# A change to a kernel

A Trainium2 kernel in Tile. Each change is traced through the code before it is run; then its result is given, and at the end why.

## The inputs

From the reference program:

~~~python
D_MODEL = 1024
BATCH = 1
SEQ = 256
DEPTH = 2
RWKV_HEADS = 8
RWKV_HEAD_DIM = 64
RWKV_DIM = RWKV_HEADS * RWKV_HEAD_DIM
DECAY_LORA = 64
AAA_LORA = 64
GATE_LORA = 128
RWKV_GN_EPS = 64e-5
MLA_HEADS = 8
QK_NOPE_DIM = 64
QK_ROPE_DIM = 32
V_HEAD_DIM = 64
Q_LORA_RANK = 256
KV_LORA_RANK = 128
MLA_DIM = MLA_HEADS * V_HEAD_DIM
ROPE_THETA = 10000.0
Q_BLOCK = 128
ATTN_SCALE = 1.0 / math.sqrt(QK_NOPE_DIM + QK_ROPE_DIM)
S5_DIM = 512
S5_GROUP = 16
S5_GROUPS = S5_DIM // S5_GROUP
S5_STATE = 64
S5_DT_MIN = 1e-3
S5_DT_MAX = 1e-1
N_BRANCHES = 3
D_FF = ((8 * D_MODEL + 3 * 256 - 1) // (3 * 256)) * 256
LN_EPS = 1e-5
RMS_EPS = 1e-6
DEEPNORM_ALPHA = (2.0 * DEPTH) ** 0.25
DEEPNORM_BETA = (8.0 * DEPTH) ** -0.25
RWKV_COLS = 3 * RWKV_DIM + DECAY_LORA + AAA_LORA + GATE_LORA
MLA_COLS = Q_LORA_RANK + KV_LORA_RANK + QK_ROPE_DIM
S5_COLS = S5_DIM
GATE_COLS = N_BRANCHES * D_MODEL
IN_COLS = RWKV_COLS + MLA_COLS + S5_COLS + GATE_COLS
~~~

The reference program's inputs, by name, type and shape:

~~~text
x: float32 [1, 256, 1024]
w_in: float32 [2, 1024, 5792]
rwkv_mu: float32 [2, 1792]
rwkv_w0: float32 [2, 512]
rwkv_w2: float32 [2, 64, 512]
rwkv_a0: float32 [2, 512]
rwkv_a2: float32 [2, 64, 512]
rwkv_g2: float32 [2, 128, 512]
rwkv_k_k: float32 [2, 512]
rwkv_k_a: float32 [2, 512]
rwkv_r_k: float32 [2, 8, 64]
rwkv_gn_g: float32 [2, 512]
rwkv_gn_b: float32 [2, 512]
rwkv_out: float32 [2, 512, 1024]
mla_q_norm: float32 [2, 256]
mla_q_up: float32 [2, 256, 768]
mla_kv_norm: float32 [2, 128]
mla_kv_up: float32 [2, 128, 1024]
mla_out: float32 [2, 512, 1024]
s5_lambda_re: float32 [2, 32, 64]
s5_lambda_im: float32 [2, 32, 64]
s5_log_step: float32 [2, 32]
s5_b_re: float32 [2, 32, 64, 16]
s5_b_im: float32 [2, 32, 64, 16]
s5_c_re: float32 [2, 32, 16, 64]
s5_c_im: float32 [2, 32, 16, 64]
s5_d: float32 [2, 512]
s5_glu: float32 [2, 512, 2048]
gate_b: float32 [2, 3, 1024]
w_out: float32 [2, 1024, 1024]
ln1_g: float32 [2, 1024]
ln1_b: float32 [2, 1024]
ffn_w1: float32 [2, 1024, 2816]
ffn_w3: float32 [2, 1024, 2816]
ffn_w2: float32 [2, 2816, 1024]
ln2_g: float32 [2, 1024]
ln2_b: float32 [2, 1024]
~~~

## The kernel

This version passes the check below. Parts that the changes do not touch are left out, as marked.

~~~python
import math
from contextlib import ExitStack
import concourse.bass as bass
import concourse.tile as tile
from concourse import mybir
from concourse._compat import with_exitstack
F32 = mybir.dt.float32
F32R = mybir.dt.float32r
I32 = mybir.dt.int32
AF = mybir.ActivationFunctionType
ALU = mybir.AluOpType
AX = mybir.AxisListType
PSUM = bass.MemoryType.PSUM
T = 256
D = 1024
L = 2
NF = 22
WRAW, WHI, AHEAD = 3, 4, 4
# ... lines 19 to 25 stand in the diff
]
ORDER2 = [
    "U K Q p0 V a0 b0 s0 a1 b1 p1 s1 i0 G0 a2 p2 l1 s2 p3 a3 l0 j0 v0 n0 s3 l2 b2 b3 l3 o3 i1 j1 v1 y0 C n1 h0 y1 h3 o1 h2 o0 X h1 f3 o2 E0 E1 E2 f0 E3 f1 f2",
    "U K Q p0 V a0 s0 a1 b0 p1 s1 i0 p2 l0 a2 b1 s2 l2 p3 b2 j0 v0 a3 s3 i1 n0 y0 l1 b3 j1 l3 v1 C h0 n1 y1 o3 X o2 E0 o0 o1 h2 E1 f0 h1 f1 h3 f3 f2 E2 E3",
]
TAB_AT = (7, 12, 17)
CPE = "SSSSSSSSSSSVSSVSSVVSVSSSSSSVVV"
# ... lines 33 to 40 stand in the diff
CH = 1024
ALPHA = (2.0 * L) ** 0.25
LN_EPS = 1e-5
# ... lines 44 to 51 stand in the diff
_o = 0
for _n, _w in (("mu", 14), ("w0", 4), ("a0", 4), ("kk", 4), ("ka", 4), ("rk", 4), ("gng", 4), ("gnb", 4),
               ("qn", 2), ("kvn", 1), ("d", 4), ("gb", 24)):
    A_COLS[_n] = (_o, _w)
    _o += _w
NA = _o
# ... lines 58 to 64 stand in the diff
PIECES = {"S": 2, "m": 4, "r": 2, "G": 2, "U": 1, "Q": 1, "l": 2, "o": 3, "h": 2, "f": 1}
LAT = 832
PART = {"b": "a", "y": "n", "j": "i", "w": "t", "K": "U", "Q": "U", "V": "U"}
def lat_at(l):
    n = 0
    for t in ORDER1[l].split():
        if t[0] == "m":
            return n
        n += PIECES.get(t[0], 0)
@with_exitstack
def trunk(ctx: ExitStack, tc: tile.TileContext, xT, xtok, ws, spA, spB, spC, sp5, lnv, cst, out, dbg=None,
# ... lines 76 to 83 stand in the diff
    per = ctx.enter_context(tc.tile_pool(name="per", bufs=1))
    wp = ctx.enter_context(tc.tile_pool(name="wp", bufs=2))
    dr = ctx.enter_context(tc.tile_pool(name="dr", bufs=1, space=bass.MemoryType.DRAM))
    pmm = ctx.enter_context(tc.tile_pool(name="pmm", bufs=3, space=PSUM))
    pmx = ctx.enter_context(tc.tile_pool(name="pmx", bufs=2, space=PSUM))
    def dump(name, ap):
        if name in dbg:
            SY.dma_start(out=dbg[name], in_=ap)
    def mmps():
        return pmm.tile([128, 512], F32, tag="mm", name="mm")
    def mxps(k):
        return pmx.tile([128, 512], F32, tag="p" + k, name="p" + k, bufs=1 if k == "c" else 2)
    def cp(k, out, in_):
        {"S": S.copy, "V": V.tensor_copy, "G": G.tensor_copy}[CPE[k]](out=out, in_=in_)
    def v2(ap, n):
        return ap.rearrange("p (a b) -> p a b", a=n)
    def bc(ap, shape):
        return ap.to_broadcast(shape)
    N5 = 16 * L
    s5 = per.tile([128, 3 * N5], F32, name="s5")
    c = per.tile([128, NC_], F32, name="c")
    halfpi = per.tile([128, 1], F32, name="halfpi")
    V.memset(halfpi, math.pi / 2)
    def C(n):
        o, w = C_COLS[n]
        return c[:, o:o + w]
    ident, blk = C("ident"), C("blk")
    ones = per.tile([128, 128], F32, name="ones")
    G.memset(ones, 1.0)
    def keep_warm(n):
        ps = mxps("b")
        for _ in range(n):
            PE.matmul(ps[:, 0:128], lhsT=ones, rhs=ones, start=True, stop=True)
    keep_warm(WARM)
    def IND(i):
        return C("ind")[:, 8 * i:8 * i + 8]
    wq = []
    state = {"next": 0}
    nchunks = CHUNKS_PER_LAYER * layers
    early = {}
    gate = []
    lat_chunks = [l * CHUNKS_PER_LAYER + lat_at(l) + i for l in range(layers) for i in range(4)]
    def w_load(i, hi, lo):
        w = LAT if i in lat_chunks else CH
        raw = wp.tile([128, CH], F32, tag="raw", name="raw", bufs=WRAW)
        for s in (slice(0, w // 2), slice(w // 2, w)) if i == 0 else (slice(0, w),):
            SY.dma_start(out=raw[:, s], in_=ws[i, :, s])
            S.copy(out=hi[:, s], in_=raw[:, s])
            if i == 0:
                V.tensor_tensor(out=lo[:, s], in0=raw[:, s], in1=hi[:, s].bitcast(F32), op=ALU.subtract)
        if i == 0:
            return
        if gate:
            V.tensor_copy(out=lo[:, 0:1], in_=gate.pop())
        n, j = divmod(i, CHUNKS_PER_LAYER)
        m = w * int(GS[24 * n + j // 3]) // 8 if j < 72 else w
        V.tensor_tensor(out=lo[:, 0:m], in0=raw[:, 0:m], in1=hi[:, 0:m].bitcast(F32), op=ALU.subtract)
        if m < w:
            G.tensor_tensor(out=lo[:, m:w], in0=raw[:, m:w], in1=hi[:, m:w].bitcast(F32), op=ALU.subtract)
    def w_early(pool, i):
        w = LAT if i in lat_chunks else CH
        early[i] = t = pool.tile([128, w], F32R, name=f"eh{i}"), pool.tile([128, w], F32R, name=f"el{i}")
        w_load(i, *t)
    def w_prefetch():
# ... lines 148 to 151 left out
        if i not in early:
            hi = wp.tile([128, CH], F32R, tag="whi", name="whi", bufs=WHI)
            lo = wp.tile([128, CH], F32R, tag="wlo", name="wlo", bufs=WHI)
            w_load(i, hi, lo)
            wq.append((hi, lo))
        else:
            wq.append(early[i])
    def w_next(ahead=AHEAD):
        while sum(w not in early.values() for w in wq) < ahead:
            if state["next"] >= nchunks:
                break
            w_prefetch()
        return wq.pop(0)
    def mm3(ps, w, x, first, last):
        (wh, wl), (xh, xl) = w, x
        PE.matmul(ps, lhsT=wh, rhs=xh, start=first, stop=False)
        PE.matmul(ps, lhsT=wh, rhs=xl, start=False, stop=False)
        PE.matmul(ps, lhsT=wl, rhs=xh, start=False, stop=last)
    def split(pool, src, shape, tag):
        hi = pool.tile(shape, F32R, tag=tag + "h", name=tag + "h")
        lo = pool.tile(shape, F32R, tag=tag + "l", name=tag + "l")
        S.copy(out=hi, in_=src)
        V.tensor_tensor(out=lo, in0=src, in1=hi.bitcast(F32), op=ALU.subtract)
        return hi, lo
    def proj(w, off, x, nk, ps):
        for k in range(nk):
            s = slice(off + 128 * k, off + 128 * (k + 1))
            mm3(ps, (w[0][:, s], w[1][:, s]), (x[0][:, k, :], x[1][:, k, :]), k == 0, k == nk - 1)
    def proj_pair(x, nk=8):
        ps = mmps()
# ... lines 182 to 206 stand in the diff
    X = (xh, xl)
    with tc.tile_pool(name="xin", bufs=1) as q:
        xr = q.tile([128, 8, T], F32, name="xr")
        for i in range(4):
            s = slice(2 * i, 2 * i + 2)
            (S if i % 2 else SY).dma_start(out=xr[:, s], in_=xT[:, s])
            if i == 0:
                w_prefetch()
        S.copy(out=halfpi, in_=halfpi)
        SY.dma_start(out=s5, in_=sp5)
        w_prefetch()
        w_prefetch()
        SY.dma_start(out=c, in_=cst)
        for i in range(4):
            s = slice(2 * i, 2 * i + 2)
            S.copy(out=xh[:, s], in_=xr[:, s])
            V.tensor_tensor(out=xl[:, s], in0=xr[:, s], in1=xh[:, s].bitcast(F32), op=ALU.subtract)
    x_dram = xtok
    mark("s5scal")
    s5m = per.tile([128, N5], F32, name="s5m")
    s5c = per.tile([128, N5], F32, name="s5c")
    s5s = per.tile([128, N5], F32, name="s5s")
    s5fr = per.tile([128, N5], F32, name="s5fr")
    s5fi = per.tile([128, N5], F32, name="s5fi")
    with tc.tile_pool(name="s5set", bufs=1) as q:
        def t5(n, dt=F32):
            return q.tile([128, N5], dt, name="t5" + n, tag="t5" + n)
        MAGIC = 12582912.0
        def exp_acc(dst, src):
            xc, n, r, pl = t5("xc"), t5("n"), t5("r"), t5("pl")
            ni = t5("ni", I32)
# ... lines 238 to 244 left out
            co = [1.0 / math.factorial(k) for k in range(9)]
# ... lines 246 to 254 left out
        V.tensor_scalar(out=lre, in0=s5[:, 0:N5], scalar1=-1e-4, scalar2=None, op0=ALU.min)
        exp_acc(step, s5[:, 2 * N5:3 * N5])
        V.tensor_tensor(out=tt, in0=lre, in1=step, op=ALU.mult)
        exp_acc(s5m, tt)
        V.tensor_tensor(out=ang, in0=lim, in1=step, op=ALU.mult)
        V.tensor_scalar(out=n, in0=ang, scalar1=1.0 / (2 * math.pi), scalar2=MAGIC, op0=ALU.mult, op1=ALU.add)
        V.tensor_scalar(out=n, in0=n, scalar1=MAGIC, scalar2=None, op0=ALU.subtract)
        V.scalar_tensor_tensor(out=h, in0=n, scalar=-6.28125, in1=ang, op0=ALU.mult, op1=ALU.add)
        V.scalar_tensor_tensor(out=h, in0=n, scalar=-1.9350051879882812e-3, in1=h, op0=ALU.mult, op1=ALU.add)
        V.scalar_tensor_tensor(out=h, in0=n, scalar=-3.0199159819567529e-7, in1=h, op0=ALU.mult, op1=ALU.add)
        V.tensor_scalar(out=h, in0=h, scalar1=0.5, scalar2=1.5707963, op0=ALU.mult, op1=ALU.min)
        V.tensor_scalar(out=h, in0=h, scalar1=-1.5707963, scalar2=None, op0=ALU.max)
        S.activation(out=sh, in_=h, func=AF.Sin)
        S.activation(out=ch, in_=h, func=AF.Sin, bias=halfpi)
        V.scalar_tensor_tensor(out=cm1, in0=sh, scalar=-2.0, in1=sh, op0=ALU.mult, op1=ALU.mult)
        V.tensor_scalar(out=s5c, in0=cm1, scalar1=1.0, scalar2=None, op0=ALU.add)
        V.scalar_tensor_tensor(out=s5s, in0=sh, scalar=2.0, in1=ch, op0=ALU.mult, op1=ALU.mult)
        V.tensor_scalar(out=mm1, in0=s5m, scalar1=-1.0, scalar2=None, op0=ALU.add)
        V.tensor_tensor(out=nre, in0=mm1, in1=s5c, op=ALU.mult)
        V.tensor_tensor(out=nre, in0=nre, in1=cm1, op=ALU.add)
        V.tensor_tensor(out=lbi, in0=s5m, in1=s5s, op=ALU.mult)
        V.tensor_tensor(out=den, in0=lre, in1=lre, op=ALU.mult)
        V.tensor_tensor(out=tt, in0=lim, in1=lim, op=ALU.mult)
        V.tensor_tensor(out=den, in0=den, in1=tt, op=ALU.add)
        V.reciprocal(out=den, in_=den)
        V.tensor_tensor(out=s5fr, in0=nre, in1=lre, op=ALU.mult)
        V.tensor_tensor(out=tt, in0=lbi, in1=lim, op=ALU.mult)
        V.tensor_tensor(out=s5fr, in0=s5fr, in1=tt, op=ALU.add)
        V.tensor_tensor(out=s5fr, in0=s5fr, in1=den, op=ALU.mult)
        V.tensor_tensor(out=s5fi, in0=lbi, in1=lre, op=ALU.mult)
        V.tensor_tensor(out=tt, in0=nre, in1=lim, op=ALU.mult)
        V.tensor_tensor(out=s5fi, in0=s5fi, in1=tt, op=ALU.subtract)
        V.tensor_tensor(out=s5fi, in0=s5fi, in1=den, op=ALU.mult)
# ... lines 288 to 290 left out
    def step(tok, run, gens):
# ... lines 292 to 297 left out
        if g is not None:
            gens[key] = g
            next(g)
    def s5_tables(l, tab, tmp, G, E):
# ... lines 302 to 306 left out
        lr, li, cc, ss = (tmp.tile([128, 16], F32, name=n, tag=n) for n in ("lr", "li", "cc", "sst"))
# ... lines 308 to 313 left out
        G.tensor_tensor(out=m2, in0=pm, in1=pm, op=ALU.mult)
        G.tensor_tensor(out=lr, in0=pm, in1=pcs, op=ALU.mult)
        G.tensor_tensor(out=li, in0=pm, in1=pss, op=ALU.mult)
        G.tensor_tensor(out=cc, in0=pcs, in1=pcs, op=ALU.mult)
        G.tensor_tensor(out=ss, in0=pss, in1=pss, op=ALU.mult)
        G.tensor_tensor(out=ct[:, :, 0], in0=cc, in1=ss, op=ALU.subtract)
        G.tensor_tensor(out=cc, in0=pcs, in1=pss, op=ALU.mult)
        G.tensor_tensor(out=st[:, :, 0], in0=cc, in1=cc, op=ALU.add)
# ... lines 322 to 326 left out
        def cmul(o_re, o_im, fr, fi, x_re, x_im):
            fr, fi = bc(v2(fr, 8).unsqueeze(3), sh4), bc(v2(fi, 8).unsqueeze(3), sh4)
# ... lines 329 to 338 left out
        G.tensor_scalar(out=cd[:, 1], in0=cd[:, 1], scalar1=-1.0, scalar2=None, op0=ALU.mult)
        G.tensor_scalar(out=li, in0=li, scalar1=-1.0, scalar2=None, op0=ALU.mult)
# ... lines 341 to 351 left out
        k0 = tab.tile([128, 8, 32], F32, name="k0", tag="k0")
        ps = mxps("b")
        for pair in range(16):
            qx, pp = pair // 2, pair % 2
            o = ps[64 * pp:64 * pp + 32, 32 * qx:32 * qx + 32]
            for ri in range(2):
                PE.matmul(o, lhsT=bd[:, qx, ri, pp, 1], rhs=cd[:, ri, qx, pp], start=(ri == 0), stop=(ri == 1),
                          skip_group_check=True)
        for pp in range(2):
            r = slice(64 * pp, 64 * pp + 32)
            cp(1, out=k0[r], in_=v2(ps[r, 0:256], 8))
        yield
        mark("s5pre")
        t2 = tmp.tile([128, 16, 32], F32, name="t2", tag="t2")
        n = 1
        while n < 128:
            w = min(n, 32)
            lc, ls = (bc(x[:, :, n - 1:n], [128, 16, w]) for x in (ct, st))
            for o in range(0, n, w):
                c0, s0, t = ct[:, :, o:o + w], st[:, :, o:o + w], t2[:, :, 0:w]
                c1, s1 = ct[:, :, n + o:n + o + w], st[:, :, n + o:n + o + w]
                E.tensor_tensor(out=c1, in0=c0, in1=lc, op=ALU.mult)
                E.tensor_tensor(out=t, in0=s0, in1=ls, op=ALU.mult)
                E.tensor_tensor(out=c1, in0=c1, in1=t, op=ALU.subtract)
                E.tensor_tensor(out=s1, in0=c0, in1=ls, op=ALU.mult)
                E.tensor_tensor(out=t, in0=s0, in1=lc, op=ALU.mult)
                E.tensor_tensor(out=s1, in0=s1, in1=t, op=ALU.add)
            n *= 2
        tb.update(ct=ct, st=st, m2=m2, cd=cd, bl=bl, k0=k0)
        yield
# ... lines 382 to 402 stand in the diff
            V.scalar_tensor_tensor(out=xk[:, b, s], in0=xk[:, b, s], scalar=rs[:, 0:1], in1=lb[:, s],
                                   op0=ALU.mult, op1=ALU.add)
            if last:
                SY.dma_start(out=out[b * 128:(b + 1) * 128, s], in_=xk[:, b, s])
                continue
            ps = mxps("a")
            for f in range(4):
                PE.transpose(ps[:, 128 * f:128 * f + 128], xk[:, b, 512 * n + 128 * f:512 * n + 128 * f + 128], ident)
            o = slice(128 * b, 128 * b + 128)
            cp(2, out=xh[:, 4 * n:4 * n + 4, o], in_=v2(ps, 4))
            V.tensor_tensor(out=xl[:, 4 * n:4 * n + 4, o], in0=v2(ps, 4),
                            in1=xh[:, 4 * n:4 * n + 4, o].bitcast(F32), op=ALU.subtract)
        yield
    def token_major(a, nk, ln, last, q, l, at):
        nonlocal x_dram
        lg = q.tile([128, D], F32, tag="lg", name="lg")
        lb = q.tile([128, D], F32, tag="lb", name="lb")
        xk = q.tile([128, 2, D], F32, tag="xk", name="xk")
        acc = [[mmps(), mmps()], [mmps(), mxps("c")]]
        def run(w, k, b, ns=(0, 1)):
            t = slice(128 * b, 128 * b + 128)
            for n in ns:
                s = slice(512 * n, 512 * n + 512)
                ah, al = a[0][:, k, t], a[1][:, k, t]
                PE.matmul(acc[b][n], lhsT=ah, rhs=w[0][:, s], start=(k == 0), stop=False)
                PE.matmul(acc[b][n], lhsT=ah, rhs=w[1][:, s], start=False, stop=False)
                PE.matmul(acc[b][n], lhsT=al, rhs=w[0][:, s], start=False, stop=(k == nk - 1))
        for k in range(nk - NST):
            if k == at:
                SY.dma_start(out=lg, in_=lnv[l, ln:ln + 1, :].to_broadcast([128, D]))
# ... lines 433 to 439 left out
        for b in range(2):
# ... lines 441 to 443 left out
            ln_.append(layer_norm(q, xk, b, acc[b], lg, lb, last, 4 * LN_EPS))
            next(ln_[b])
            if (LNL if last else LNO) == 0:
                next(ln_[b])
        if (LNL if last else LNO) == 1:
            next(ln_[0])
            next(ln_[1])
        if not last:
# ... lines 452 to 456 left out
    for l in range(layers):
        P, O = ("left", "right") if l % 2 == 0 else ("right", "left")
        mark("s5proj")
        pa = per.tile([128, NA], F32, tag="pa", name="pa")
        pc = per.tile([128, 1536], F32, tag="pc", name="pc")
# ... lines 462 to 465 left out
        dv = per.tile([128, 14 + 4 + 4 + 4 + 4 + 24], F32, tag="dv", name="dv")
# ... lines 467 to 488 left out
        def gate_pair(n, fp, dst):
            mark("gates")
            ps = proj_pair(X)
            for j in range(2):
                f = 2 * fp + j
                S.activation(out=dst[:, j], in_=ps[:, 256 * j:256 * j + 256], func=AF.Tanh,
                             bias=hgb[:, 8 * n + f:8 * n + f + 1], scale=0.5)
        def mix_in(dst, ps, col):
            S.activation(out=dst, in_=ps, func=AF.Identity, scale=omu[:, col:col + 1])
# ... lines 498 to 501 left out
        def rw_unit(fp):
# ... lines 503 to 506 left out
            if fp == 2:
                S.activation(out=ld[0:64], in_=ld[0:64], func=AF.Tanh)
                S.activation(out=dg, in_=dg, func=AF.Tanh, scale=0.5)
                V.tensor_scalar(out=dg, in0=dg, scalar1=1.0, scalar2=0.5, op0=ALU.add, op1=ALU.mult)
        SW = list(range(16, 32)) + list(range(16))
        cq, ckr = mlain[:, 0:2], mlain[:, 2:4]
        kr = ckr[:, 1]
        def latents(q):
            mark("mlaproj")
            acc = [mmps(), mmps()]
            def go(w, j, b):
                t = slice(128 * b, 128 * b + 128)
                for k in (2 * j, 2 * j + 1):
                    s = slice(416 * (k % 2), 416 * (k % 2) + 416)
                    PE.matmul(acc[b][:, 0:416], lhsT=xh[:, k, t], rhs=w[0][:, s], start=(k == 0), stop=False)
                    PE.matmul(acc[b][:, 0:416], lhsT=xh[:, k, t], rhs=w[1][:, s], start=False, stop=False)
                    PE.matmul(acc[b][:, 0:416], lhsT=xl[:, k, t], rhs=w[0][:, s], start=False, stop=(k == 7))
            if l:
                w4 = [w_next() for _ in range(4)]
                for b in range(2):
                    for j in range(4):
                        go(w4[j], j, b)
            else:
                for j in range(4):
                    w = w_next()
                    for b in range(2):
                        go(w, j, b)
            lt = q.tile([128, 2, 416], F32, name="lt")
            for b in range(2):
                cp(3, out=lt[:, b], in_=acc[b][:, 0:416])
            return lt
        def mla_norm(q, lt):
            mark("mlaproj")
            sq = q.tile([128, 2, T], F32, tag="ga", name="sqm").rearrange("p a t -> p (a t)")[:, 0:256]
# ... lines 541 to 552 stand in the diff
            ka, kb = (q.tile([128, 2, 32], F32, name=n) for n in ("ka", "kb"))
            k4 = q.tile([128, 2, 4, 32], F32, name="k4")
            kt, ctk, stk = lt[:, :, 384:416], v2(C("ctk"), 2), v2(C("stk"), 2)
            V.tensor_tensor(out=ka, in0=kt, in1=ctk, op=ALU.mult)
            V.tensor_tensor(out=kb[:, :, 0:16], in0=kt[:, :, 16:32], in1=stk[:, :, 0:16], op=ALU.mult)
            V.tensor_tensor(out=kb[:, :, 16:32], in0=kt[:, :, 0:16], in1=stk[:, :, 16:32], op=ALU.mult)
            V.tensor_tensor(out=k4, in0=bc(ka.unsqueeze(2), [128, 2, 4, 32]), in1=bc(kb.unsqueeze(2), [128, 2, 4, 32]),
                            op=ALU.add)
            ps = mxps("b")
            for i in range(2):
                for b in range(2):
                    PE.transpose(ps[:, 256 * i + 128 * b:256 * i + 128 * b + 128], lt[:, b, 128 * i:128 * i + 128], ident)
            for i in range(2):
                S.activation(out=cq[:, i], in_=ps[:, 256 * i:256 * i + 256], func=AF.Identity, scale=A("qn", i))
            ps = mxps("b")
            for b in range(2):
                PE.transpose(ps[:, 128 * b:128 * b + 128], lt[:, b, 256:384], ident)
                PE.transpose(ps[:, 256 + 128 * b:256 + 128 * b + 128], k4[:, b].rearrange("p a c -> p (a c)"), ident)
            S.activation(out=ckr[:, 0], in_=ps[:, 0:256], func=AF.Identity, scale=A("kvn"))
            cp(4, out=kr, in_=ps[:, 256:512])
        if l == 0:
            s5stack = ExitStack()
            tab = s5stack.enter_context(tc.tile_pool(name="tab0", bufs=1, side="right"))
        with tc.tile_pool(name=f"s5p{l}", bufs=1, side=P) as q:
            u = q.tile([128, 4, 2, 128], F32, tag="u", name="u")
            U2 = q.tile([128, 8, 128], F32, tag="U2", name="U2")
            def s5_in(fp):
                mark("s5proj")
                ps = proj_pair(X)
                for i in range(2):
# ... lines 583 to 604 left out
            def s5_tile(F):
# ... lines 606 to 609 left out
                for pp in range(2):
# ... lines 611 to 620 left out
                    V.tensor_tensor(out=a, in0=ps4, in1=bc(ct[:, prs, :].unsqueeze(2), sh4), op=ALU.mult)
                    V.tensor_tensor(out=b, in0=ps4, in1=bc(st_[:, prs, :].unsqueeze(2), sh4), op=ALU.mult)
# ... lines 623 to 627 left out
                for pp in range(2):
                    prs = slice(4 * F + pp, 4 * F + pp + 3, 2)
                    for qq in range(2):
                        j = 4 * F + 2 * qq + pp
                        for ri in range(2):
                            V.tensor_tensor_scan(out=z[:, pp, qq, ri], data0=bc(m2[:, j:j + 1], [128, 128]),
# ... lines 634 to 636 left out
                    V.tensor_tensor(out=a, in0=z[:, pp], in1=bc(ct[:, prs, :].unsqueeze(2), sh4), op=ALU.mult)
# ... lines 638 to 647 left out
                for par in range(2):
                    for i, (ci, which, ri) in enumerate(((0, 0, 0), (0, 1, 1), (1, 1, 0), (1, 0, 1))):
                        for j in range(4):
                            qq, pp = j // 2, j % 2
                            lt = cd[:, ci + (2 if par == 0 else 0), 2 * F + qq, pp]
                            src = prods[pp][which][:, qq, ri]
                            if par == 0:
                                PE.matmul(ps[32 * j:32 * j + 32, 1:128], lhsT=lt, rhs=src[:, 0:127], start=False,
                                          stop=(i == 3), skip_group_check=True)
                            else:
                                PE.matmul(ps[32 * j:32 * j + 32, 128:256], lhsT=lt, rhs=src, start=(i == 0),
                                          stop=(i == 3), skip_group_check=True)
                V.scalar_tensor_tensor(out=yc5[:, F, :].rearrange("p (c i) -> p i c", i=2), in0=u[:, F], scalar=A("d", F),
                                       in1=v2(ps[:, 0:256], 2), op0=ALU.mult, op1=ALU.add)
                yield
            def s5_gelu(i):
# ... lines 664 to 666 left out
                S.activation(out=g, in_=yc5[:, s], func=AF.Square)
                if GE == "V":
                    V.tensor_scalar(out=g, in0=g, scalar1=0.044715, scalar2=1.0, op0=ALU.mult, op1=ALU.add)
                else:
                    S.activation(out=g, in_=g, func=AF.Identity, scale=0.044715, bias=ones[:, 0:1])
                V.tensor_tensor(out=g, in0=g, in1=yc5[:, s], op=ALU.mult)
                S.activation(out=g, in_=g, func=AF.Tanh, scale=math.sqrt(2.0 / math.pi))
# ... lines 674 to 676 left out
            run = {"S": s5_in, "T": s5_tables0, "m": lat, "N": lambda _: mla_norm(q, lts[0]), "r": rw_unit, "P": layer_params, "t": s5_tile,
# ... lines 678 to 683 left out
        def glu_unit(fp):
# ... lines 685 to 692 left out
            S.activation(out=tg, in_=v2(pg, 2), func=AF.Tanh, scale=0.25)
            V.scalar_tensor_tensor(out=tg, in0=tg, scalar=1.0, in1=v2(pa_, 2), op0=ALU.add, op1=ALU.mult)
            V.scalar_tensor_tensor(out=M[:, fs], in0=M[:, fs], scalar=1.0, in1=tg, op0=ALU.add, op1=ALU.mult)
        def out_half(n, y, sc, fp, gate):
            mark("outp")
            w = w_next()
            ps = mmps()
            for j in range(2):
                proj(w, 512 * j, y, 4, ps[:, 256 * j:256 * j + 256])
            fs = slice(2 * fp, 2 * fp + 2)
            V.scalar_tensor_tensor(out=gate, in0=gate, scalar=1.0, in1=v2(ps, 2), op0=ALU.add, op1=ALU.mult)
            V.scalar_tensor_tensor(out=M[:, fs], in0=M[:, fs], scalar=sc, in1=gate, op0=ALU.mult, op1=ALU.add)
        gstack, mstack = ExitStack(), ExitStack()
        mq = mstack.enter_context(tc.tile_pool(name=f"mla{l}", bufs=1, side=O))
        q = mixed.enter_context(tc.tile_pool(name=f"rw{l}", bufs=1, side=P))
        if True:
            yA = ypair()
            fixed = []
            n12 = q.tile([128, 8, 32], F32, name="n12")
            G.memset(n12, 0.0)
            for i in range(2):
                fixed.append(q.tile([128, 8, 64], F32, name=f"DTf{i}"))
                G.memset(fixed[i], 0.0)
            S0 = q.tile([128, 2, 3, 128], F32, name="S0")
            G.memset(S0, 0.0)
            st8 = [dict() for _ in range(4)]
            pair = [dict() for _ in range(2)]
            def t1(tag, shape=(128, T), bufs=1):
                return q.tile(list(shape), F32, tag=tag, name=tag, bufs=bufs)
            mark("rwprep")
            sq = t1("Mk", (128, 4, T), NMK)
            for f in range(4):
                S.activation(out=sq[:, f], in_=kr_[:, f, 0], func=AF.Square, scale=A("kk", f))
            ps = mxps("b")
            for b in range(2):
                for f in range(4):
# ... lines 729 to 737 stand in the diff
                kf, rf = kr_[:, f, 0], kr_[:, f, 1]
                if e == 0:
                    pr["gam"] = t1("gam", (128, 2, 3), 2)
                    pr["ST"] = t1("ST", (128, 2, 2, 2, 2, 64), 2)
                    pr["bon"] = t1("bon", (128, 2, T), 2)
                ps = mxps("a")
                PE.matmul(ps[:, 0:256], lhsT=w2a2[0:64, 128 * f:128 * f + 128], rhs=ld[0:64], start=True, stop=True)
                uu = t1("uu")
                S.activation(out=uu, in_=ps[:, 0:256], func=AF.Tanh, bias=hw0[:, f:f + 1], scale=0.5)
                ps = mxps("a")
                PE.matmul(ps[:, 0:256], lhsT=w2a2[64:128, 128 * f:128 * f + 128], rhs=ld[64:128], start=True, stop=True)
                ta = t1("ta")
                S.activation(out=ta, in_=ps[:, 0:256], func=AF.Tanh, bias=ha0[:, f:f + 1], scale=0.5)
                Gc = t1("Gc", (128, 4, 65))
                G.memset(Gc[:, :, 0:1], 0.0)
                for b in range(4):
                    V.tensor_tensor_scan(out=Gc[:, b, 1:65], data0=ones[:, 0:64], data1=uu[:, 64 * b:64 * b + 64],
                                         initial=0.0, op0=ALU.add, op1=ALU.add)
                E = t1("E", (128, 4, 65))
                V.tensor_tensor(out=E, in0=Gc, in1=bc(Gc[:, :, 32:33], [128, 4, 65]), op=ALU.subtract)
                gam = pr["gam"][:, e]
                V.tensor_tensor(out=gam, in0=E[:, 0:3, 64], in1=E[:, 1:4, 0], op=ALU.subtract)
                S.activation(out=gam, in_=gam, func=AF.Exp, scale=CDEC)
                be = t1("uu", (128, 4, 64))
                S.activation(out=be, in_=E[:, :, 1:65], func=AF.Exp, scale=-CDEC)
                S.activation(out=E, in_=E, func=AF.Exp, scale=CDEC)
                rkk = t1("kr", (128, 2, 2, 64))
                G.tensor_copy(out=rkk, in_=bc(rsk[:, :, 2 * f:2 * f + 2].unsqueeze(3), [128, 2, 2, 64]))
                ps = mxps("a")
                for b in range(2):
                    PE.transpose(ps[:, 128 * b:128 * b + 128], rkk[:, b].rearrange("p h n -> p (h n)"), ident)
                kk = t1("kk")
                V.scalar_tensor_tensor(out=kk, in0=ps[:, 0:256], scalar=A("kk", f), in1=kf, op0=ALU.mult, op1=ALU.mult)
                kp = t1("kp")
                V.tensor_scalar(out=kp, in0=ta, scalar1=hka[:, f:f + 1], scalar2=oka[:, f:f + 1], op0=ALU.mult, op1=ALU.add)
                V.tensor_tensor(out=kp, in0=kp, in1=kf, op=ALU.mult)
                kr = t1("kr")
                V.scalar_tensor_tensor(out=kr, in0=kp, scalar=A("rk", f), in1=rf, op0=ALU.mult, op1=ALU.mult)
                BK = t1("BK", (128, 2, 4, 64))
                V.scalar_tensor_tensor(out=v2(kf, 4), in0=v2(kk, 4), scalar=-1.0, in1=E[:, :, 0:64],
                                       op0=ALU.mult, op1=ALU.mult)
                V.tensor_tensor(out=v2(rf, 4), in0=v2(rf, 4), in1=E[:, :, 1:65], op=ALU.mult)
# ... lines 780 to 785 left out
                BKt = t1("BKt", (128, 3, 128), 4)
# ... lines 787 to 791 left out
                cp(7, out=BKt, in_=v2(ps[:, 0:384], 3))
# ... lines 793 to 801 left out
                S.activation(out=pr["bon"][:, e], in_=pr["bon"][:, e], func=AF.Identity, bias=A("gnb", f))
                d.update(AR=AR, BK=BK, BKt=BKt)
            def scores(f):
# ... lines 805 to 807 left out
                Mk = t1("Mk", (128, 2, 4, 2, 64), NMK)
# ... lines 809 to 821 left out
            def inverse(g):
# ... lines 823 to 825 left out
                P32 = t1("P32", (128, 8, 32))
# ... lines 827 to 831 left out
                N16, DT, s16, t16 = (t1(n, (128, 8, 16)) for n in ("N16", "DT", "s16", "t16"))
                V.tensor_scalar(out=N16, in0=P32[:, :, 0:16], scalar1=C("lo"), scalar2=None, op0=ALU.mult)
                V.scalar_tensor_tensor(out=N16, in0=P32[:, :, 16:32], scalar=C("hi"), in1=N16, op0=ALU.mult, op1=ALU.add)
                V.tensor_scalar(out=N12[:, :, 16:32], in0=P32[:, :, 16:32], scalar1=C("lo"), scalar2=None, op0=ALU.mult)
                cp(11, out=DT, in_=bc(C("i16").unsqueeze(1), [128, 8, 16]))
                for j in range(15, 0, -1):
                    w = 16 - j
                    V.stream_shuffle(out=s16[:, :, 0:w], in_=DT[:, :, j:16], mask=[j] * 16 + [16 + j] * 16)
                    V.tensor_tensor(out=t16[:, :, 0:w], in0=s16[:, :, 0:w], in1=bc(N16[:, :, j:j + 1], [128, 8, w]), op=ALU.mult)
                    V.tensor_tensor(out=DT[:, :, j:16], in0=DT[:, :, j:16], in1=t16[:, :, 0:w], op=ALU.add)
                DT32, D32, W = (t1(n, (128, 8, 32)) for n in ("DT32", "D32", "P32"))
                V.tensor_scalar(out=DT32[:, :, 0:16], in0=DT, scalar1=C("lo"), scalar2=None, op0=ALU.mult)
                V.tensor_scalar(out=DT32[:, :, 16:32], in0=DT, scalar1=C("hi"), scalar2=None, op0=ALU.mult)
# ... lines 845 to 855 left out
                cp(12, out=W, in_=v2(ps[:, 0:256], 8))
                ps = mxps("b")
                blocks(ps, W, DT32)
                V.tensor_tensor(out=DT32, in0=DT32, in1=v2(ps[:, 0:256], 8), op=ALU.add)
# ... lines 860 to 870 left out
                for i in (1, 3):
                    r = slice(32 * i, 32 * i + 32)
                    cp(14, out=W[r], in_=v2(ps[r, 0:256], 8))
# ... lines 874 to 879 left out
                for i in (0, 2):
                    r = slice(32 * i, 32 * i + 32)
                    cp(15, out=DTf[r, :, 32:64], in_=v2(ps[r, 0:256], 8))
                yield
            def solve(g):
# ... lines 885 to 889 left out
                for b in range(4):
# ... lines 891 to 901 left out
                    RH = t1("Gc", (128, 4, 65))[:, :, 0:64]
                    cp(16, out=RH[rb], in_=v2(ps[rb, 0:256], 4))
# ... lines 904 to 910 left out
                    if b < 3:
                        ps = mxps("b")
                        for e in range(2):
                            for h in range(2):
                                o = slice(64 * h, 64 * h + 64)
                                po = ps[o, 64 * e:64 * e + 64]
                                if b:
                                    PE.matmul(po, lhsT=ident[:, o], rhs=S0[:, e, b - 1, o], start=True, stop=False,
                                              skip_group_check=True)
                                PE.matmul(po, lhsT=BKts[e][:, b, o], rhs=ST[:, e, c2, i, h, :], start=(b == 0), stop=True,
                                          skip_group_check=True)
                        for h in range(2):
                            o = slice(64 * h, 64 * h + 64)
                            V.tensor_tensor(out=S0[o, :, b, o], in0=v2(ps[o, 0:128], 2),
                                            in1=bc(gam[o, :, b:b + 1], [64, 2, 64]), op=ALU.mult)
                ps = mxps("b")
                for e in range(2):
                    for b in range(4):
                        r, o = slice(64 * (b % 2), 64 * (b % 2) + 64), 256 * (b // 2) + 128 * e
                        if b:
                            PE.matmul(ps[r, o:o + 128], lhsT=ARs[e][:, 1, b, :], rhs=S0[:, e, b - 1], start=True, stop=False,
                                      skip_group_check=True)
                        for h in range(2):
                            PE.matmul(ps[r, o + 64 * h:o + 64 * h + 64], lhsT=Mks[e][:, h, b, 1, :],
                                      rhs=ST[:, e, b // 2, b % 2, h, :], start=(b == 0), stop=True, skip_group_check=True)
                yT, sm = t1("yT", (128, 8, 64)), t1("ssm", (128, 8))
                V.tensor_reduce(out=sm, in_=v2(ps, 8), axis=AX.X, op=ALU.add)
                V.tensor_scalar(out=sm, in0=sm, scalar1=-1.0 / 64, scalar2=None, op0=ALU.mult)
                V.tensor_tensor(out=yT, in0=v2(ps, 8), in1=bc(sm.unsqueeze(2), [128, 8, 64]), op=ALU.add)
                pr["yT"] = yT
            def norm(g):
                mark(f"rwgn{g}")
                pr = pair[g]
# ... lines 944 to 953 stand in the diff
                ps = mxps("c")
                for i in range(4):
                    PE.transpose(ps[:, 256 * (i % 2) + 128 * (i // 2):256 * (i % 2) + 128 * (i // 2) + 128],
                                 yT[:, 2 * i:2 * i + 2].rearrange("p h n -> p (h n)"), ident)
                yc = t1("BK", (128, 512))
                for e in range(2):
                    V.scalar_tensor_tensor(out=yc[:, 256 * e:256 * e + 256], in0=ps[:, 256 * e:256 * e + 256],
                                           scalar=A("gng", f0 + e), in1=pr["bon"][:, e], op0=ALU.mult, op1=ALU.add)
                ps = mxps("c")
                for e in range(2):
                    f = f0 + e
                    PE.matmul(ps[:, 256 * e:256 * e + 256], lhsT=g2w[:, 128 * f:128 * f + 128], rhs=dg, start=True, stop=True)
                V.tensor_tensor(out=yc, in0=ps, in1=yc, op=ALU.mult)
                fs = slice(f0, f0 + 2)
                cp(20, out=yA[0][:, fs], in_=v2(yc, 2))
                V.tensor_tensor(out=yA[1][:, fs], in0=v2(yc, 2), in1=yA[0][:, fs].bitcast(F32), op=ALU.subtract)
                yield
            qa = mq.tile([128, 8, T], F32, name="qa")
            ka = mq.tile([128, 8, T], F32, name="ka")
            for x in (qa, ka):
                G.memset(x[96:128, 0::2], 0.0)
                G.memset(x[0:32, 1::2], 0.0)
            for i in range(2):
                r = slice(64 - 32 * i, 96 - 32 * i)
                G.tensor_copy(out=ka[r, i::2], in_=bc(kr[r].unsqueeze(1), [32, 4, T]))
            vt = mq.tile([128, 2, 512], F32, name="vt")
            am3 = C("amask").unsqueeze(1)
            mqs = []
            yB = ypair()
            acc_o = {}
            def mla_up():
                with tc.tile_pool(name=f"up{l}", bufs=1, side=O) as uq:
                    for _ in mla_up_(uq):
                        yield
                mqs.append(mstack.enter_context(tc.tile_pool(name=f"at{l}", bufs=1, side=O)))
                mqs.extend(mqs[0].tile([128, 2, 8], F32, name=n) for n in ("mxv", "sm"))
                yield
            def mla_up_(uq):
                cqs = split(uq, cq, [128, 2, T], "cqs")
                cks = split(uq, ckr[:, 0:1], [128, 1, T], "cks")
                cosb = bc(C("cos").unsqueeze(1), [128, 2, T])
                sinb = bc(C("sin").unsqueeze(1), [128, 2, T])
# ... lines 996 to 1001 left out
                cp(21, out=qr, in_=v2(ps, 2))
# ... lines 1003 to 1011 left out
                for fp in range(2):
# ... lines 1013 to 1015 left out
                    for i in range(2):
                        r = slice(64 * i, 64 * i + 64)
                        cp(22, out=ka[r, 4 * fp + i:4 * fp + 4:2], in_=v2(ps[r], 2))
# ... lines 1019 to 1021 left out
                for fp in range(2):
# ... lines 1023 to 1025 left out
                    for i in range(2):
                        r = slice(64 * i, 64 * i + 64)
                        cp(23, out=qa[r, 4 * fp + i:4 * fp + 4:2], in_=v2(ps[r], 2))
# ... lines 1029 to 1034 left out
            def attn(hg):
# ... lines 1036 to 1039 left out
                for b in range(2):
# ... lines 1041 to 1046 left out
                    msk = bc(am3[:, :, 256 - n:256], [128, 2, n])
                    V.tensor_tensor(out=dst, in0=v2(ps[:, 0:2 * n], 2), in1=msk, op=ALU.add)
# ... lines 1049 to 1051 left out
                for b in range(2):
                    for i in range(2):
                        d = Pt[:, i, 0:128] if b == 0 else Pt[:, i, 128:384]
                        e = 2 * hg + i
                        S.activation(out=d, in_=d, func=AF.Exp, bias=mxv[:, b, e:e + 1], scale=ATT_SCALE,
# ... lines 1057 to 1079 left out
                if hg % 2 == 1:
                    cp(26, out=yB[0][:, hg // 2::2], in_=v2(po, 2))
                    V.tensor_tensor(out=yB[1][:, hg // 2::2], in0=v2(po, 2),
# ... lines 1083 to 1085 left out
            def close(_):
                mstack.close()
                gq = gstack.enter_context(tc.tile_pool(name=f"g0{l}", bufs=1, side=O))
# ... lines 1089 to 1106 left out
            run = {"G": lambda fp: gate_pair(2, fp, M[:, 2 * fp:2 * fp + 2]), "p": prep, "s": scores, "i": inverse, "v": solve, "n": norm, "a": attn, "U": lambda _: mla_up(),
                   "C": close, "X": free, "E": ffn_early, "l": glu_unit, "o": branch1,
# ... lines 1109 to 1113 left out
        with tc.tile_pool(name=f"mg{l}", bufs=1, side=P) as q:
# ... lines 1115 to 1119 left out
        with tc.tile_pool(name=f"ff{l}", bufs=1, side=O) as q:
            hh = q.tile([128, NF, T], F32R, name="hh")
            hl = q.tile([128, NF, T], F32R, name="hl")
            def swiglu(a, g, w):
                th = q.tile([128, T], F32, tag="th", name="th", bufs=2)
                th = th[:, 0:w]
                S.activation(out=th, in_=a, func=AF.Tanh, scale=0.5)
# ... lines 1127 to 1130 left out
            for b in range(2):
# ... lines 1132 to 1142 left out
                cp(28, out=hh[:, 0:2, t], in_=v2(ps[:, 0:256], 2))
                V.tensor_tensor(out=hl[:, 0:2, t], in0=v2(ps[:, 0:256], 2), in1=hh[:, 0:2, t].bitcast(F32),
# ... lines 1145 to 1170 left out
                    w_early(se, first + i)
            with tc.tile_pool(name=f"mh{l}", bufs=1, side=P) as q2:
                token_major((hh, hl), NF, 2, l == layers - 1, q2, l, 12)
def _constants():
    import numpy as np
    c = np.zeros((128, NC_), np.float32)
    p = np.arange(128)
    def put(n, a):
        o, w = C_COLS[n]
        c[:, o:o + w] = np.reshape(a, (128, w))
    put("ident", np.eye(128))
    b = (p[:, None] // 64 == p[None, :] // 64).astype(np.float32)
    put("blk", b)
    ind = np.zeros((128, 4, 8))
    for f in range(4):
        ind[:64, f, 2 * f] = 1
        ind[64:, f, 2 * f + 1] = 1
    put("ind", ind)
    pos = np.arange(T, dtype=np.float32)
    inv = np.float32(10000.0) ** (-np.arange(0, 32, 2, dtype=np.float32) / np.float32(32))
    ang = (pos[:, None] * inv[None, :].astype(np.float32)).astype(np.float64)
    cos, sin = np.cos(ang).T, np.sin(ang).T
    put("cos", np.tile(np.concatenate([cos, cos], 0), (4, 1)))
    put("sin", np.tile(np.concatenate([-sin, sin], 0), (4, 1)))
    am = np.zeros((128, 256))
    am[:, 128:] = np.where(p[None, :] <= p[:, None], 0.0, -1e30)
    put("amask", am)
    ct = np.concatenate([cos, cos], 0).T.reshape(2, 128, 32).transpose(1, 0, 2)
    st = np.concatenate([-sin, sin], 0).T.reshape(2, 128, 32).transpose(1, 0, 2)
    put("ctk", ct.reshape(128, 64))
    put("stk", st.reshape(128, 64))
# ... lines 1202 to 1208 stand in the diff
    put("ng1", -(p >= 64).astype(np.float32))
    return c
def _pack(inp):
    import numpy as np
    g = {k: np.asarray(v) for k, v in inp.items()}
    x = g["x"][0]
    nl = g["w_in"].shape[0]
    def tiles(w):
        K, M = w.shape
        return w.reshape(K // 128, 128, M // 128, 128).transpose(2, 1, 0, 3)
    def chunks(w, per):
        t = tiles(w)
        n = t.shape[0] // per
        return t.reshape(n, per, 128, -1).transpose(0, 2, 1, 3).reshape(n, 128, -1)
    def rows(w):
        K = w.shape[0]
        return w.reshape(K // 128, 128, 1024)
    def wide(w):
        return w.reshape(4, 2, 128, -1).transpose(0, 2, 1, 3).reshape(4, 128, -1)
    ws = []
    for l in range(nl):
        w = g["w_in"][l]
        r, k, v, lora, dg = w[:, 0:512], w[:, 512:1024], w[:, 1024:1536], w[:, 1536:1664], w[:, 1664:1792]
        m = w[:, 1792:2208]
        s5, gt = w[:, 2208:2720], w[:, 2720:]
        qu = g["mla_q_up"][l].reshape(256, 8, 96)
        qu = np.concatenate([qu[:, :, :64].reshape(256, 512), qu[:, :, 64:].reshape(256, 256)], 1)
        ku = g["mla_kv_up"][l].reshape(128, 8, 128)
        kn = ku[:, :, :64].reshape(128, 512)
        qc = chunks(qu, 2)
        wup = [np.concatenate([qc[2], chunks(kn, 4)[0]], 1)[None], np.concatenate([qc[0], qc[1]], 1)[None]]
# ... lines 1240 to 1242 left out
        def cutup(c, a):
            a = a.reshape(-1, *a.shape[-2:])
            n = {"S": 2, "r": 7}.get(c, 4)
            for i, x in enumerate(np.split(a, n)):
                piece[f"{c}{i}"] = x
        cutup("S", chunks(s5, 1))
# ... lines 1249 to 1253 left out
        g1 = chunks(gt[:, 1024:2048], 1).reshape(4, 2, 128, 1024)
        cutup("o", np.concatenate([g1, chunks(g["mla_out"][l], 2)[:, None]], 1))
# ... lines 1256 to 1270 left out
        spA.append(np.concatenate([cols(a) for a in (
            mu, g["rwkv_w0"][l], g["rwkv_a0"][l], g["rwkv_k_k"][l], g["rwkv_k_a"][l], g["rwkv_r_k"][l].reshape(-1),
            g["rwkv_gn_g"][l], g["rwkv_gn_b"][l], g["mla_q_norm"][l], g["mla_kv_norm"][l], g["s5_d"][l],
            g["gate_b"][l].reshape(-1))], 1))
# ... lines 1275 to 1287 left out
        spB.append(np.concatenate([diag(a) for a in (br, bi, cr, ci)], 1))
# ... lines 1289 to 1304 left out
def kernel(**inputs):
# ... lines 1306 to 1310 left out
    for name in _ORDER:
        a = packed[name]
        arrays[f"in_{name}"] = a
        args.append(nc.dram_tensor(f"in_{name}", a.shape, mybir.dt.from_np(a.dtype), kind="ExternalInput").ap())
# ... lines 1315 to 1319 left out
~~~

## The check

Each version is built for the chip and then run in the instruction-level simulator with its race detector on. The run must end, and the outputs must be finite and agree with the reference within bounds. A version can fail by a data race, a semaphore race, a deadlock, NaN or inf, wrong values, a read of memory that it has not written, or a refusal by the build. The simulator fills memory that was never written with NaN and refuses most reads of bytes that still belong to an earlier tile. Tile gives a tile its slot at its first write; tiles of one tag take their slots in the order in which the code first writes them, while other ready work may be reordered; a deadlock over slots is found when the kernel is built.

## Change 1, to the kernel above

~~~diff
--- before.py
+++ after.py
@@ -19,7 +19,6 @@
 NST = 4
 NMK = 4
 TE_ = "VG"
-NE_ = "GGGVV"
 ORDER1 = [
     "S0 m S1 P r0 T0 T1 r1 N T2 r2 t0 w0 r3 G3 t1 t2 w1 r4 r5 w2 t3 w3 g0 G1 r6 G2 g1",
     "m S0 S1 P N t0 r0 r1 r2 t1 r3 w0 w1 t2 t3 g0 r4 r5 w2 w3 G3 G1 G2 r6 G0 g1",
@@ -33,8 +32,7 @@
 GE = "S"
 GS = "888888788888888888888888877888888888888888857555"
 LNO = 1
-GATE, GAT = 3, 1
-LV = "GG"
+GATE = 3
 LNL = 1
 WARM = 12
 EL = 2
@@ -44,8 +42,6 @@
 RMS_EPS = 1e-6
 GN_EPS = 64e-5
 ATT_SCALE = 1.0 / math.sqrt(96.0)
-RS_S = [2.0 ** (-13.0 / 27.0), 2.0 ** (-4.0 / 9.0), 2.0 ** (-1.0 / 3.0)]
-RS_MAGIC = float(0x5f3759df - 2 ** 30) + math.log2(RS_S[0]) * 2.0 ** 23
 CDEC = -0.5 * math.exp(-0.5)
 CHUNKS_PER_LAYER = 138
 A_COLS = {}
@@ -58,7 +54,7 @@
 C_COLS = {}
 _o = 0
 for _n, _w in (("ident", 128), ("blk", 128), ("ind", 32), ("cos", 256), ("sin", 256),
-               ("amask", 256), ("ctk", 64), ("stk", 64), ("i16", 16), ("lo", 1), ("hi", 1), ("nw", 3), ("g0", 1), ("g1", 1), ("ng0", 1), ("ng1", 1)):
+               ("amask", 256), ("ctk", 64), ("stk", 64), ("i16", 16), ("lo", 1), ("hi", 1), ("g0", 1), ("g1", 1), ("ng0", 1), ("ng1", 1)):
     C_COLS[_n] = (_o, _w)
     _o += _w
 NC_ = _o
@@ -76,8 +72,6 @@
           layers=L, mark=None):
     nc = tc.nc
     V, S, PE, SY, G = nc.vector, nc.scalar, nc.tensor, nc.sync, nc.gpsimd
-    NE = [{"G": G, "V": V}[x] for x in NE_]
-    NL = [{"G": G, "V": V}[x] for x in LV]
     TE = [{"G": G, "V": V}[x] for x in TE_]
     dbg = dbg or {}
     mark = mark or (lambda n: None)
@@ -182,25 +176,8 @@
         for j in range(2):
             proj(w_next(), 0, x, nk, ps[:, 256 * j:256 * j + 256])
         return ps
-    def newton(pool, nx, shape, tag, out=None, E=V):
-        yi = pool.tile(shape, I32, name=tag + "i", tag=tag + "i")
-        a = pool.tile(shape, F32, name=tag + "a", tag=tag + "a")
-        E.tensor_scalar(out=yi, in0=nx.bitcast(I32), scalar1=-0.5, scalar2=RS_MAGIC, op0=ALU.mult, op1=ALU.add)
-        y = yi.bitcast(F32)
-        for i in range(3):
-            if shape[1:] == [1]:
-                E.tensor_scalar(out=a, in0=y, scalar1=nx, scalar2=y, op0=ALU.mult, op1=ALU.mult)
-                E.tensor_scalar(out=y, in0=a, scalar1=C("nw")[:, i:i + 1], scalar2=y, op0=ALU.add, op1=ALU.mult)
-                continue
-            E.tensor_tensor(out=a, in0=y, in1=nx, op=ALU.mult)
-            E.tensor_tensor(out=a, in0=a, in1=y, op=ALU.mult)
-            E.tensor_scalar(out=a, in0=a, scalar1=3.0 * RS_S[i] ** 2, scalar2=None, op0=ALU.add)
-            o, a_, y_ = y, a, y
-            if i == 2 and out is not None:
-                o = out
-                a_, y_ = bc(a.unsqueeze(len(shape)), list(out.shape)), bc(y.unsqueeze(len(shape)), list(out.shape))
-            E.tensor_tensor(out=o, in0=a_, in1=y_, op=ALU.mult)
-        return y if out is None else out
+    def rsqrt(out, in_, eps):
+        G.tensor_scalar(out=out, in0=in_, scalar1=eps, scalar2=-0.5, op0=ALU.add, op1=ALU.pow)
     mark("xin")
     xh = per.tile([128, 8, T], F32R, name="xh")
     xl = per.tile([128, 8, T], F32R, name="xl")
@@ -382,21 +359,20 @@
     def layer_norm(q, xk, b, acc, lg, lb, last, eps):
         st = q.tile([128, 2, 6], F32, tag="st", name="st", bufs=2)
         mv = q.tile([128, 2], F32, tag="mv", name="mv", bufs=2)
-        ve = q.tile([128, 1], F32, tag="ve", name="ve", bufs=2)
+        rs = q.tile([128, 1], F32, tag="rs", name="rs", bufs=2)
         for n in range(2):
             s = slice(512 * n, 512 * n + 512)
             V.scalar_tensor_tensor(out=xk[:, b, s], in0=xk[:, b, s], scalar=2.0 * ALPHA, in1=acc[n],
                                    op0=ALU.mult, op1=ALU.add)
             V.bn_stats(out=st[:, n, :], in_=xk[:, b, s])
         V.bn_aggr(out=mv, in_=st)
-        V.tensor_scalar(out=ve, in0=mv[:, 1:2], scalar1=-1.0, scalar2=-eps, op0=ALU.mult, op1=ALU.add)
-        rs = newton(q, ve, [128, 1], f"lnn{b}", E=NL[b] if last else NE[b])
+        rsqrt(rs, mv[:, 1:2], eps)
         for n in range(2):
             s = slice(512 * n, 512 * n + 512)
             V.scalar_tensor_tensor(out=xk[:, b, s], in0=xk[:, b, s], scalar=mv[:, 0:1], in1=lg[:, s],
                                    op0=ALU.subtract, op1=ALU.mult)
         if b and not last:
-            gate.extend([(ve if GAT == 1 else rs)[:, 0:1]] * GATE)
+            gate.extend([mv[:, 1:2]] * GATE)
         yield
         for n in range(2):
             s = slice(512 * n, 512 * n + 512)
@@ -541,12 +517,10 @@
             ss = q.tile([128, 2, 2], F32, name="ssm", tag="ssm")
             for b in range(2):
                 S.activation(out=sq, in_=lt[:, b, 0:256], func=AF.Square, scale=1.0 / 16, accum_out=ss[:, b, 0:1])
-                S.activation(out=sq[:, 0:128], in_=lt[:, b, 256:384], func=AF.Square, scale=1.0 / 8,
+                S.activation(out=sq[:, 0:128], in_=lt[:, b, 256:384], func=AF.Square, scale=128.0 ** -0.5,
                              accum_out=ss[:, b, 1:2])
-            for i in range(2):
-                V.tensor_scalar(out=ss[:, :, i], in0=ss[:, :, i], scalar1=-1.0 / (1 + i), scalar2=-RMS_EPS,
-                                op0=ALU.mult, op1=ALU.add)
-            rs = newton(q, ss, [128, 2, 2], "nwm", E=NE[3])
+            rs = q.tile([128, 2, 2], F32, name="rsm", tag="rsm")
+            rsqrt(rs, ss, RMS_EPS)
             for b in range(2):
                 S.activation(out=lt[:, b, 0:256], in_=lt[:, b, 0:256], func=AF.Identity, scale=rs[:, b, 0:1])
                 S.activation(out=lt[:, b, 256:384], in_=lt[:, b, 256:384], func=AF.Identity, scale=rs[:, b, 1:2])
@@ -729,9 +703,9 @@
                     PE.matmul(ps[:, 8 * b:8 * b + 8], lhsT=sq[:, f, 128 * b:128 * b + 128], rhs=IND(f),
                               start=(f == 0), stop=(f == 3))
             ssk = t1("ssk", (128, 2, 8))
-            V.tensor_scalar(out=ssk, in0=v2(ps[:, 0:16], 2), scalar1=1e-12, scalar2=-1.0,
-                            op0=ALU.max, op1=ALU.mult)
-            rsk = newton(q, ssk, [128, 2, 8], "nwk", E=NE[2])
+            V.tensor_scalar(out=ssk, in0=v2(ps[:, 0:16], 2), scalar1=1e-12, scalar2=None, op0=ALU.max)
+            rsk = t1("rsk", (128, 2, 8))
+            rsqrt(rsk, ssk, 0.0)
             def prep(f):
                 mark(f"rwprep{f}")
                 d, pr, e = st8[f], pair[f // 2], f % 2
@@ -944,10 +918,10 @@
                 f0 = 2 * g
                 yT, ysq = pr["yT"], t1("BK", (128, 8, 64))
                 ss = t1("ssn", (128, 8))
-                S.activation(out=ysq, in_=yT, func=AF.Square)
+                S.activation(out=ysq, in_=yT, func=AF.Square, scale=1.0 / 8)
                 V.tensor_reduce(out=ss, in_=ysq, axis=AX.X, op=ALU.add)
-                V.tensor_scalar(out=ss, in0=ss, scalar1=-1.0 / 64, scalar2=-GN_EPS, op0=ALU.mult, op1=ALU.add)
-                rs = newton(q, ss, [128, 8], "nwn", E=NE[4])
+                rs = t1("rsn", (128, 8))
+                rsqrt(rs, ss, GN_EPS)
                 V.tensor_tensor(out=yT, in0=yT, in1=bc(rs.unsqueeze(2), [128, 8, 64]), op=ALU.mult)
                 yield
                 mark(f"rwgn{g}")
@@ -1202,7 +1176,6 @@
     put("i16", (p[:, None] % 16 == np.arange(16)[None, :]))
     put("lo", p % 32 < 16)
     put("hi", p % 32 >= 16)
-    put("nw", np.broadcast_to(3.0 * np.square(RS_S), (128, 3)))
     put("g0", p < 64)
     put("g1", p >= 64)
     put("ng0", -(p < 64).astype(np.float32))
~~~

### Trace

1. The hunks, in order.
 - Constants: `NE_`, `GAT`, `LV`, `RS_S` and `RS_MAGIC` go. `GATE = 3` stays.
 - `C_COLS` loses `("nw", 3)`, so the `c` tile is three columns narrower.
 - The lists `NE` and `NL` go.
 - `newton` becomes `rsqrt(out, in_, eps)`, one `G.tensor_scalar` with `add` then `pow`.
 - `layer_norm`: tag `ve` becomes `rs` (`[128, 1]`, bufs 2), and the gate now hands on `mv[:, 1:2]`.
 - `mla_norm`: the second Square scale becomes `128.0 ** -0.5`, and tile `rsm` `[128, 2, 2]` is new.
 - `rwprep`: the sign goes from `ssk`, and `rsk` `[128, 2, 8]` is new.
 - `norm`: Square has scale 1/8, and `rsn` `[128, 8]` is new.
 - `_constants` drops `put("nw", ...)`.
 No PSUM bank or hand semaphore is touched.

2. Do removed names survive elsewhere? The users of `NE` were indices 0 and 1 (`NE[b]` in `layer_norm`), 2 (`nwk`), 3 (`nwm`) and 4 (`nwn`). `NL[b]` sat on the same line as `NE[b]`. All five entries of `"GGGVV"` are accounted for, and each call is rewritten. `GAT` had one printed user, the removed ternary. `RS_S` was read in `newton`, `RS_MAGIC` and `put("nw")`, all gone. No printed line calls any of them. Lines left out cannot be examined.

3. Does the narrower `c` shift anything? Offsets come from the loop `C_COLS[_n] = (_o, _w)`, and both the kernel's `C(n)` and the host's `put` read that table. `hi` ends at the old place; `g0`, `g1`, `ng0` and `ng1` each move down by 3. `NC_` sizes the SBUF tile `c` and the host array `np.zeros((128, NC_))`, so `SY.dma_start(out=c, in_=cst)` still matches if `cst` is the packed array. Every remaining name has its `put`, or is in unchanged code. Columns are fp32, so a shift of 12 bytes keeps element alignment.

4. Is the sole new instruction legal where it runs? `G.tensor_scalar(out=out, in0=in_, scalar1=eps, scalar2=-0.5, op0=ALU.add, op1=ALU.pow)`. GpSimd cannot access PSUM, according to the PSUM page of the Trainium skill. The four inputs are `mv[:, 1:2]`, `ss`, `ssk` and `ss` again, all pool tiles in SBUF; the PSUM read in `rwprep` stays on `V.tensor_scalar(out=ssk, in0=v2(ps[:, 0:16], 2), ...)`. The outputs `rs`, `rsm`, `rsk` and `rsn` are SBUF fp32 tiles. Both scalars are immediates. Whether `pow` is accepted for this engine is something the Trainium skill does not say; this remains the residual doubt about the build. The two-scalar form itself already runs on G, as in the old `newton` with `E=G`.

5. Layer norm values. Old: `ve = -var - eps`, and Newton gave 1/sqrt(var + eps) from the negated argument. New: `rs = (mv[:, 1:2] + eps) ** -0.5`. The callers pass `4 * LN_EPS` as `eps`, unchanged, which fits the factor `2.0 * ALPHA`. The sign that `newton` wanted is gone along with `newton`. `rs` is read as `scalar=rs[:, 0:1]` in the second half, and its shape `[128, 1]` matches. Variance is nonnegative and `eps` positive, so the base is above zero and no NaN arises.

6. MLA norm by numbers. Column 0: scale 1/16 gives sum/256, then formerly -1/(1+0), so the mean over 256. Column 1: formerly sum/64 times 1/2, which is sum/128. The new scale squares to 1/128, giving sum/128 directly. Both get `RMS_EPS`. Does every byte of `ss` exist before G reads it? For b = 0 and 1, `ss[:, b, 0:1]` and `ss[:, b, 1:2]` are written through `accum_out`: four columns of four. `rs[:, b, 0:1]` and `rs[:, b, 1:2]` then scale the two slices as before.

7. Key norm and group norm. `ssk` is `max(sum, 1e-12)`, `eps` is 0.0, and the largest result is 1e6, finite. The old form negated the same maximum. In `norm`, Square with scale 1/8 gives y²/64, the reduce gives sum/64, and `GN_EPS` is added: equal to the old value. `ysq` has no printed reader besides the reduce. `yT` stays unscaled and is multiplied by `rs`.

8. Does the gate now point at something shorter-lived? Old: `ve`, tag with bufs 2, in `q`. New: `mv`, tag with bufs 2, in the same `q`, also first written once per b. For b = 1 the list receives three copies of `mv[:, 1:2]`; up to three later `w_load` calls pop one and run `V.tensor_copy(out=lo[:, 0:1], in_=gate.pop())`. The mv of b = 0 takes one slot, that of b = 1 the other, and a third allocation needs another `token_major`, with its own pool as `ve` had. `mv` is written by `V.bn_aggr` on both columns, so the read bytes exist. The copied value is then overwritten: the subtract covers columns from 0 to `m`, where `m` is positive since the smallest digit of `GS` is 5.

9. Can a new tag collide or wait on itself? `rs` has two slots for b = 0 and b = 1 and is read within its own generator. `rsk` is bufs 1, written once per layer pool, and read by all four `prep` calls. `rsn` is bufs 1, written for g = 0 and g = 1; its last reader is `V.tensor_tensor(out=yT, ...)` before the yield, so the first release precedes the second write without any circular demand. `ssn` is read only by `rsqrt`. Two working tiles per call are replaced by one, so space shrinks.

10. Ordering. The chain is V or S producer, G `pow`, then V, S or G consumer (`G.tensor_copy(out=rkk, ...)` for `rsk`). The Q7 cores are not ordered by consecutive instructions, according to the skill's GPSIMD page, but this copy reads the same partitions as its producer wrote; and Tile generates the semaphores for the tile accesses anyway. Moving `nwm` and `nwn` from V to G adds one G instruction each. Neither depends on a later G instruction.

11. Does `rsqrt` pick up the wrong `G`? `s5_tables` has a parameter called `G`, but `rsqrt` is defined directly in `trunk` and sees `nc.gpsimd`. It does not use the local `C`, `E` or `V`.

12. Weighing: the arithmetic is the same at all four places, tags and lifetimes close, and space falls. The riskiest new access is the `pow` on GpSimd, which the SBUF-only fp32 operands and positive bases of steps 4 to 7 support, save for the engine's acceptance of that operation. The gate read of `mv` closes on the same pool and slot count as `ve`. A pass is the forecast, with a build refusal of `pow` the leading alternative.

Verdict before the run: it passes the check (chance of passing: 80 in 100).

### Result

The version was refused by the build.

~~~text
AssertionError: tensor_scalar on nc.gpsimd: op0=add and op1=pow must each be one of bypass, add, subtract, mult, max, min, is_equal, is_gt, is_ge, is_le, is_lt, the Pool engine's TENSOR_SCALAR op set (neuron-cc: NCC_IXCG966 "Instruction engine check failed (Pool)"; a bit-vector op pair is a Vector-engine-only form there, NCC_IBIR766). not_equal and the bit-vector ops run on nc.vector.tensor_scalar; divide, pow, mod and abs_max on neither engine's tensor_scalar
  line 274, in step: g = run[c](i)
  line 651, in <lambda>: run = {"S": s5_in, "T": s5_tables0, "m": lat, "N": lambda _: mla_norm(q, lts[0]), "r": rw_unit, "P": layer_params, "t": s5_tile,
  line 523, in mla_norm: rsqrt(rs, ss, RMS_EPS)
  line 180, in rsqrt: G.tensor_scalar(out=out, in0=in_, scalar1=eps, scalar2=-0.5, op0=ALU.add, op1=ALU.pow)
~~~

## Trying a fix

Step 4 left this fault open: `rsqrt` at line 180, reached from `mla_norm` line 523, pairs `add` with `pow`, which neither engine's `tensor_scalar` takes. Patching the helper serves all four callers; the Trainium skill's ScalarE page advises VectorE's reciprocal followed by `Sqrt`.

~~~diff
--- before.py
+++ after.py
@@ -178,5 +178,7 @@
         return ps
     def rsqrt(out, in_, eps):
-        G.tensor_scalar(out=out, in0=in_, scalar1=eps, scalar2=-0.5, op0=ALU.add, op1=ALU.pow)
+        G.tensor_scalar(out=out, in0=in_, scalar1=eps, scalar2=None, op0=ALU.add)
+        V.reciprocal(out=out, in_=out)
+        S.activation(out=out, in_=out, func=AF.Sqrt)
     mark("xin")
     xh = per.tile([128, 8, T], F32R, name="xh")
~~~

The remaining `add` is in the accepted set, and `V.reciprocal` and `S.activation` already run in place on SBUF fp32 tiles. Every base is positive: at least 1e-12 for `ssk`, so at most 1e6 comes out. No tile is added. The new risks are the accuracy of the `Sqrt` table against the bounds, the added handoffs between engines, and a fault in later code that the early refusal hid. None looks likely. Chance of passing: 86 in 100.

The patched version passed the check.

The run confirms that the check accepts the split into `add`, `V.reciprocal` and `AF.Sqrt`, and that the values stay within bounds; the patched version was not run on a chip. The patch cures the fault at all four callers, and `newton` with its constants stays removed. It gives up the single GpSimd instruction: each root now crosses G, V and S in turn.

## Why change 1 failed

The rule comes from the build's message: an operation's legality belongs to the instruction form as well as to the engine, so both operations of a GpSimd `tensor_scalar` must be in that form's set. No shape, value or memory enters into it. Before the change, `newton` kept these norms inside the set, with only `mult` and `add` and an integer view in place of a power.

On a chip. The build refuses this version, so no program exists and nothing reaches a chip.

The trace in hindsight. Step 4 stopped short of the fault. It quoted the right instruction and named the acceptance of `pow` as "the residual doubt about the build", but left that doubt open. Its supporting remark, "The two-scalar form itself already runs on G", concerned pairs made of `mult` and `add` alone, and so said nothing of `pow`.

The printed code gave a warning rather than proof: every other printed `tensor_scalar` on either engine uses only `add`, `subtract`, `mult`, `max` or `min`, and the removed `newton` went through an integer bit trick and three iterations instead of a power. The exact operation set comes from the message.

Step 12 did name a refusal of `pow` as the leading alternative, but its forecast of a pass was wrong: the SBUF-only fp32 operands and positive bases that it took as support have no bearing on which operations the form accepts. The arithmetic of steps 5 to 7 agrees with the passing run of the patched version, and step 8's account of the `mv` slots holds.

To carry over. When a change gives an engine's `tensor_scalar` an ALU operation that no other printed `tensor_scalar` on that engine uses, check that operation against the engine's set for that instruction form; that the two-scalar form runs there with other operations settles nothing.
